# A change to a kernel

A Trainium2 kernel in Tile for eight cores. Each change is traced through the code before it is run; then its result is given, and at the end why.

## The inputs

From the reference program:

~~~python
D_MODEL = 1024
BATCH = 1
SEQ = 256
DEPTH = 2
N_BRANCHES = 4
BRANCH_WIDTH = D_MODEL // N_BRANCHES
MOBA_HEADS = 4
MOBA_HEAD_DIM = BRANCH_WIDTH // MOBA_HEADS
MOBA_BLOCK = 256
MOBA_TOPK = 3
Q_BLOCK = 128
CONV_WIDTH = 3
POOL_WINDOWS = (2, 4, 8, 16)
POOL_GROUP = BRANCH_WIDTH // len(POOL_WINDOWS)
DIFF_HEADS = 4
DIFF_V_DIM = BRANCH_WIDTH // DIFF_HEADS
DIFF_QK_DIM = DIFF_V_DIM // 2
REL_BUCKETS = 32
REL_MAX_DIST = 128
N_ATTN_HEADS = MOBA_HEADS + DIFF_HEADS
N_MIX_SLICES = 10
W_IN_WIDTH = N_MIX_SLICES * BRANCH_WIDTH + N_BRANCHES * D_MODEL
D_FF_DENSE = 2816
N_EXPERTS = 8
TOP_K_EXPERTS = 2
D_FF_EXPERT = 3584
N_DENSE = (DEPTH + 1) // 2
N_MOE = DEPTH // 2
RMS_EPS = 1e-6
SUBLN_EPS = 1e-5
NEG_INF = -1e30
kernel_name = "hybrid_moba_conv_pool_diffattn_moe"
_drawn_inputs = setup_float32
def setup_float32(seed: int = 0) -> dict:
    key = jax.random.key(0)
    ks = jax.random.split(key, 20)
    def nrm(k, shape, scale):
        return jax.random.normal(k, shape, jnp.float32) * scale
    return {
        "x": nrm(ks[0], (BATCH, SEQ, D_MODEL), 1.0),
        "bias_table": nrm(ks[1], (REL_BUCKETS, N_ATTN_HEADS), 0.5),
        "mix_norm_g": 1.0 + nrm(ks[2], (DEPTH, D_MODEL), 0.05),
        "w_in": nrm(ks[3], (DEPTH, D_MODEL, W_IN_WIDTH), D_MODEL ** -0.5),
        "conv_w": nrm(ks[4], (DEPTH, CONV_WIDTH, BRANCH_WIDTH), CONV_WIDTH ** -0.5),
        "pool_w": nrm(ks[5], (DEPTH, len(POOL_WINDOWS), POOL_GROUP, POOL_GROUP), POOL_GROUP ** -0.5),
        "pool_scale": 1.0 + nrm(ks[6], (DEPTH, BRANCH_WIDTH), 0.1),
        "diff_lambda": nrm(ks[7], (DEPTH, 4, DIFF_QK_DIM), 0.1),
        "diff_subln_g": 1.0 + nrm(ks[8], (DEPTH, DIFF_V_DIM), 0.05),
        "branch_proj": nrm(ks[9], (DEPTH, N_BRANCHES, BRANCH_WIDTH, D_MODEL), BRANCH_WIDTH ** -0.5),
        "w_out": nrm(ks[10], (DEPTH, D_MODEL, D_MODEL), D_MODEL ** -0.5),
        "ffn_norm_g": 1.0 + nrm(ks[11], (DEPTH, D_MODEL), 0.05),
        "dense_w1": nrm(ks[12], (N_DENSE, D_MODEL, D_FF_DENSE), D_MODEL ** -0.5),
        "dense_w3": nrm(ks[13], (N_DENSE, D_MODEL, D_FF_DENSE), D_MODEL ** -0.5),
        "dense_w2": nrm(ks[14], (N_DENSE, D_FF_DENSE, D_MODEL), D_FF_DENSE ** -0.5),
        "moe_router": nrm(ks[15], (N_MOE, D_MODEL, N_EXPERTS), D_MODEL ** -0.5),
        "moe_w1": nrm(ks[16], (N_MOE, N_EXPERTS, D_MODEL, D_FF_EXPERT), D_MODEL ** -0.5),
        "moe_w3": nrm(ks[17], (N_MOE, N_EXPERTS, D_MODEL, D_FF_EXPERT), D_MODEL ** -0.5),
        "moe_w2": nrm(ks[18], (N_MOE, N_EXPERTS, D_FF_EXPERT, D_MODEL), D_FF_EXPERT ** -0.5),
        "final_norm_g": 1.0 + nrm(ks[19], (D_MODEL,), 0.05),
    }
def setup_float32(seed=0):
    import zlib
    import numpy as np
    out = dict(_drawn_inputs(seed))
    spreads = {}
    factors = {}
    for name, (base, spread) in spreads.items():
        noise = np.random.default_rng([zlib.crc32(name.encode()), seed]).standard_normal(out[name].shape)
        drawn = base * np.exp(spread * noise) if base else spread * noise
        out[name] = __import__('jax').numpy.asarray(drawn.astype(out[name].dtype))
    for name, factor in factors.items():
        out[name] = (out[name] * factor).astype(out[name].dtype)
    return out
def setup_inputs():
    return {k: jnp.asarray(v).astype(jnp.bfloat16) for k, v in setup_float32(0).items()}
~~~

## The kernel

This version passes the check below. Parts that the changes do not touch are left out, as marked.

~~~python
import math
import numpy as np
import concourse.bass as bass
from concourse import mybir
AX = ("core_a", "core_b", "hbm")
BF = mybir.dt.bfloat16
HF = mybir.dt.float16
F32 = mybir.dt.float32
FR = mybir.dt.float32r
ACT = mybir.ActivationFunctionType
ALU = mybir.AluOpType
X = mybir.AxisListType.X
# ... lines 13 to 15 left out
EPS = 1e-6
SUBLN_EPS = 1e-5
# ... lines 18 to 42 left out
def _tables():
# ... lines 44 to 55 left out
    cst = np.zeros((8, 128, 16), np.float32)
# ... lines 57 to 79 left out
def kernel(tc, ins, outs):
    import ml_dtypes
    nc = tc.nc
    V, S, T, G, SY = nc.vector, nc.scalar, nc.tensor, nc.gpsimd, nc.sync
# ... lines 84 to 92 left out
    KB = 1024
    W0 = 112 * KB
    with tc.sbuf_pool(name="wp", bufs=1) as wp, tc.sbuf_pool(name="cp", bufs=1) as cp, \
# ... lines 96 to 98 left out
        def ps(shape, dtype=F32):
            cnt[0] += 1
            n = 1
            for q in shape[1:]:
                n *= q
            t = pp.tile([128, 2048 // mybir.dt.size(dtype)], dtype, tag="ps", name=f"ps{cnt[0]}")
            v = t[0:shape[0], 0:n]
            if len(shape) == 3:
                v = v.rearrange("p (a b) -> p a b", a=shape[1])
            return v
        def tmp(shape, dtype, tag, pool=None):
            cnt[0] += 1
            return (pool or ap).tile(shape, dtype, tag=tag, name=f"{tag}_{cnt[0]}")
# ... lines 112 to 127 left out
        early, mix, ffn, moe, setup = (region(p) for p in ("early", "mix", "ffn", "moe", "setup"))
        def after(dma, inst):
            tc.add_manual_dep(dma.ins, inst.ins.name, mybir.DependencyInfo(mybir.DependencyClass.Sync, mybir.DependencyReason.DATA), reason="pace")
# ... lines 131 to 135 left out
        S.dma_start(out=c128[:], in_=c128_d[:, :].rearrange("p (a b) -> p a b", a=3))
        ident, tri, flipm = (c128[:, j, :] for j in range(3))
        prm = early([32, 128], BF, "prm")
        V.memset(prm[:], 0.0)
        S.dma_start(out=prm[0:8, :], in_=ins["mix_norm_g"][0].rearrange("(k p) -> k p", p=128))
        ohs = early([33, 512], BF, "ohs")
        G.dma_start(out=ohs[:], in_=oh_d[:, :])
        tcol = early([33, 1], BF, "tcol")
        V.memset(tcol[32:33, :], NEG)
        G.dma_start(out=tcol[0:32, :], in_=ins["bias_table"][:, :])
        prm2 = setup([32, 128], BF, "prm2")
        V.memset(prm2[:], 0.0)
        G.dma_start(out=prm2[1:3, :], in_=ins["ffn_norm_g"][:, :])
        G.dma_start(out=prm2[3:4, :], in_=ins["final_norm_g"][:].rearrange("(a p) -> a p", a=1))
        G.dma_start(out=prm2[4:10, 64:96], in_=ins["conv_w"][:, :, :].rearrange("l i c -> (l i) c"))
        G.dma_start(out=prm2[10:12, 96:128], in_=ins["pool_scale"][:, :])
        G.dma_start(out=prm2[12:14, 0:64], in_=ins["diff_subln_g"][:, :])
        dl = setup([128, 2, 4, 32], BF, "dl")
        G.dma_start(out=dl[:], in_=ins["diff_lambda"][:, :, :].rearrange("l a d -> (l a d)").partition_broadcast(128))
        identh = cp.tile([128, 128], HF, name="identh")
# ... lines 156 to 158 left out
        onesb = cp.tile([128, 128], BF, name="onesb")
# ... lines 160 to 162 left out
        mhalf = cp.tile([128, 2], F32, name="mhalf")
# ... lines 164 to 166 left out
        W = {}
        def w_tile(name, shape, off):
            W[name] = wp.tile(shape, BF, name=name, offset=off)
            return W[name]
        gate_on = [None]
        def ld(out, in_):
            d = SY.dma_start(out=out, in_=in_)
            if gate_on[0] is not None:
                after(d, gate_on[0])
# ... lines 176 to 181 left out
        def load_qkv(l):
            w = ins["w_in"][l].rearrange("(k p) n -> p k n", p=128)
            base = (pid % 4) * 64 + (pid // 4) * 1792
            for j in range(3):
                ld(W[f"wqk{l}"][:, :, 64 * j:64 * j + 64] if j < 2 else W[f"wvp{l}"][:, :, 0:64], w[:, :, bass.ds(base + 256 * j, 64)])
            ld(W[f"wvp{l}"][:, :, 64:128], w[:, :, bass.ds((pid // 2) * 64 + 1536, 64)])
        def load_cv(l):
            w = ins["w_in"][l].rearrange("(k p) n -> p k n", p=128)
            for j in range(3):
                ld(W[f"wcv{l}"][:, :, 32 * j:32 * j + 32], w[:, :, bass.ds(pid * 32 + 768 + 256 * j, 32)])
            ld(W[f"pw{l}"][0:64, :], ins["pool_w"][l, 0])
        def load_g(l, bs):
            w = ins["w_in"][l].rearrange("(k p) n -> p k n", p=128)
            for b in bs:
                ld(W[f"wg{l}"][:, b, :, :], w[:, :, bass.ds(pid * 128 + 2560 + 1024 * b, 128)])
        def load_po(l):
            bp, pj = ins["branch_proj"][l], W[f"pj{l}"]
            for b, p0, h0, nr, nh in ((0, 0, 0, 4, 4), (3, 64, 0, 4, 4), (1, 0, 4, 8, 2), (2, 0, 6, 8, 2)):
                ld(pj[p0:p0 + 16 * nr, h0:h0 + nh, :], bp[b].rearrange("(q h) n -> q h n", h=nh))
            ld(W[f"wo{l}"][:], ins["w_out"][l].rearrange("(p k) n -> p k n", p=128))
        off = mix_tiles(0, W0)
        for nm, shape, n in (("d1", [128, 8, 352], 5632), ("d3", [128, 8, 352], 5632), ("d2", [128, 3, 1024], 6144)):
            w_tile(nm, shape, off)
            off += n
        mix_tiles(1, off)
        cst = cp.tile([128, 16], F32, name="cst")
        xo_b = setup([128, 2, 128], BF, "xo_b")
        PM = wp.tile([128, 2, 256], BF, name="PM", offset=W0 + 55 * KB)
        def first_small():
            SY.dma_start(out=cst[:], in_=cst_d[bass.ds(pid, 1), :, :].rearrange("a p n -> (a p) n"))
            SY.dma_start(out=PM[:], in_=pm_d[bass.ds(pid, 1), :, :].rearrange("a p (i t) -> (a p) i t", i=2))
            SY.dma_start(out=prm2[0:1, :], in_=ins["mix_norm_g"][1:2, bass.ds(pid * 128, 128)])
            SY.dma_start(out=xo_b[:], in_=xv[:, :, bass.ds(pid * 128, 128)])
# ... lines 215 to 226 stand in the diff
        s2 = ins["moe_w2"][0, 0].rearrange("(f p) n -> p f n", p=128)
        def half(which, q, h):
            lst, src, o = ((mw1, s1, 0), (mw2, s2, W0), (mw3, s3, 56 * KB))[which - 1]
            if lst[q] is None:
                shape = [128, 4, 1024] if which == 2 else [128, 8, 512]
                lst[q] = wp.tile(shape, BF, name=f"mw{which}_{q}", offset=o + 8 * KB * q)
            if which == 2:
                ld(lst[q][:, 2 * h:2 * h + 2, :], src[:, 4 * q + 2 * h:4 * q + 2 * h + 2, :])
            else:
                ld(lst[q][:, 4 * h:4 * h + 4, :], src[:, 4 * h:4 * h + 4, 512 * q:512 * q + 512])
        order = [(w, q, h) for q in range(7) for w in (1, 3) for h in range(2)] + [(2, q, h) for q in range(7) for h in range(2)]
        def moe_next(n):
            for _ in range(n):
# ... lines 240 to 245 stand in the diff
                T.matmul(pd, lhsT=identh[:], rhs=src, start=True, stop=True)
        order_guard = tc.manual_schedule(engines={mybir.EngineType.PE, mybir.EngineType.DVE, mybir.EngineType.Activation})
        order_guard.__enter__()
        ss = cp.tile([128, 2], F32, name="ss0")
        junk = early([128, 1024], BF, "junk")
# ... lines 251 to 263 stand in the diff
        V.tensor_copy(brow[:], pb)
        BT = wp.tile([128, 2, 256], BF, name="BT", offset=W0 + 54 * KB)
        bw = brow[0:1, :]
# ... lines 267 to 286 stand in the diff
            return R
        GM1, GF0, GF1, GFIN, CW, PSC, SLN = 0, 1, 2, 3, 4, 10, 12
        par = cp.tile([128, 32], F32, name="par")
        rt = cp.tile([128, 8], F32, name="rt")
        cdg = cp.tile([128, 2, 3, 32], HF, name="cdg")
        gsub = cp.tile([128, 2], F32, name="gsub")
        ls = cp.tile([128, 4], F32, name="ls")
        le = cp.tile([128, 4], F32, name="le")
        neglam = cp.tile([128, 2], F32, name="neglam")
        lamv = cp.tile([128, 2, 2], F32, name="lamv")
        V.memset(lamv[:], 1.0)
        xT = cp.tile([128, 256], F32, name="xT")
        xgo = cp.tile([128, 256], F32, name="xgo")
        gh = cp.tile([128, 4], F32, name="gh")
        lp = setup([128, 4, 32], F32, "lp")
        G.tensor_tensor(lp[:].rearrange("p (l a) d -> p l a d", l=2), dl[:, :, 0::2, :], dl[:, :, 1::2, :], op=ALU.mult)
        def params():
            pt = ps([128, 32], BF)
            T.transpose(pt, prm2[:], ident[0:32, 0:32])
            V.tensor_copy(par[:], pt)
            V.tensor_reduce(ls[:], lp[:], axis=X, op=ALU.add)
            S.activation(le[:], ls[:], ACT.Exp)
            for l in range(2):
                V.tensor_tensor(neglam[:, l:l + 1], le[:, 2 * l + 1:2 * l + 2], le[:, 2 * l:2 * l + 1], op=ALU.subtract)
                V.tensor_scalar(lamv[:, l, 1:2], neglam[:, l:l + 1], -lam_init[l], cst[:, 2:3], op0=ALU.add, op1=ALU.mult)
            for l in range(2):
                V.tensor_scalar(gsub[:, l:l + 1], par[:, SLN + l:SLN + l + 1], cst[:, 5 + l:6 + l], cst[:, 7:8], op0=ALU.mult, op1=ALU.add)
            for j in range(6):
                G.tensor_scalar(cdg[64:96, j // 3, j % 3, :], identh[64:96, 64:96], par[64:96, CW + j:CW + j + 1], None, op0=ALU.mult)
        def params2():
            V.tensor_scalar(gh[:], par[:, 0:4], 0.5, None, op0=ALU.mult)
            px = ps([128, 256], BF)
            for i in range(2):
                T.transpose(px[:, 128 * i:128 * i + 128], xo_b[:, i, :], ident)
            S.copy(out=xT[:], in_=px)
            G.tensor_scalar(xgo[:], xT[:], par[:, GF0:GF0 + 1], None, op0=ALU.mult)
            G.tensor_copy(rt[:], rt_b[:])
        def gather(src, pat="R p f -> S p R f", **kw):
            dst = tmp([128, 8, 256], HF, "gath", gp)
            how = "rearrange" if "p S f" in pat.split("->")[0] else "repeat"
            with tc.collective(replica_groups=RG, shared_outs=[dst[:]], sems=1) as cc:
                inc = cc.remote_dma_broadcast_einops(dst[:], src, remote_sem=cc.sems[0], **{how: pat}, **kw)
                cc.wait_inc(cc.sems[0], inc, acquire=[dst[:]])
            return dst
        def residual(psrc):
            V.scalar_tensor_tensor(xT[:], in0=psrc, scalar=0.5, in1=xT[:], op0=ALU.mult, op1=ALU.add)
        def scaled(out, psrc, gcol):
            return V.scalar_tensor_tensor(out, in0=psrc, scalar=gh[:, gcol:gcol + 1], in1=xgo[:], op0=ALU.mult, op1=ALU.add)
        def prescale(gcol):
            V.tensor_scalar(xgo[:], xT[:], par[:, gcol:gcol + 1], None, op0=ALU.mult)
        def norm_hop(psrc, gcol, gnext):
            xg = tmp([128, 256], HF, "xg")
            scaled(xg[:], psrc, gcol)
            residual(psrc)
            sq = tmp([128, 256], BF, "sq")
            S.activation(sq[:], xT[:], ACT.Square, scale=1.0 / 32)
            pr = ps([128, 2])
            for i in range(2):
                T.matmul(pr[:, i:i + 1], lhsT=sq[:, 128 * i:128 * i + 128], rhs=onesb[:, 0:1], start=True, stop=True)
            warm_pe(xg[:], 10)
            row = tmp([128, 2], F32, "row")
# ... lines 348 to 358 stand in the diff
                i1 = cc.remote_dma_broadcast_einops(xgT[:], xg[:], remote_sem=cc.sems[0], repeat="R p f -> S p R f")
                i2 = cc.remote_dma_broadcast_einops(rows[:], row[:], remote_sem=cc.sems[1], repeat="R p f -> S p R f")
                cc.wait_inc(cc.sems[0], i1, acquire=[xgT[:]])
                cc.wait_inc(cc.sems[1], i2, acquire=[rows[:]])
            prescale(gnext)
            rsum = tmp([128, 2], F32, "rsum")
            V.tensor_reduce(rsum[:], rows[:].rearrange("p r f -> p f r"), axis=X, op=ALU.add)
            rtok = tmp([128, 2], F32, "rtok")
            G.tensor_tensor(rtok[:], rsum[:], mhalf[:], op=ALU.pow)
            return xgT, rtok
        def mixer(l, XG, R, rtok):
            wqk, wvp, wcv, wg, pj, wo, pw = (W[f"{n}{l}"] for n in ("wqk", "wvp", "wcv", "wg", "pj", "wo", "pw"))
# ... lines 371 to 387 stand in the diff
                    T.matmul(sc[i][:, m, :], lhsT=flipm, rhs=BT[:, i, 0:128 * (i + 1)], start=True, stop=False)
                    T.matmul(sc[i][:, m, :], lhsT=Q[:, m, 128 * i:128 * i + 128], rhs=K[:, 0:128 * (i + 1)], start=False, stop=True)
            nm = [mix([128, 2], F32, f"nm{i}") for i in range(2)]
            sm = [mix([128, 2], F32, f"sm{i}") for i in range(2)]
            E = [mix([128, 2, 128], HF, "E0"), mix([128, 2, 256], HF, "E1")]
            for i in (1, 0):
# ... lines 394 to 401 stand in the diff
                    T.matmul(pv[:, i, :], lhsT=XG[:, k, 128 * i:128 * i + 128], rhs=wvp[:, k, :], start=k == 0, stop=k == 7)
# ... lines 403 to 435 stand in the diff
                        T.matmul(pa[1][:, kt, :] if i else pa[0], lhsT=E[i][:, m, 128 * kt:128 * kt + 128], rhs=dm[i][:, m, :], start=m == 0, stop=m == 1)
                if i:
# ... lines 438 to 469 stand in the diff
                V.tensor_scalar(dn[:, i, :], identh[:], rr[:, i:i + 1], None, op0=ALU.mult)
# ... lines 471 to 482 stand in the diff
                incs = [cc.remote_dma_broadcast_einops(Y[:, h0:h1, :], mine[p0:p1, :], remote_sem=sem, repeat="R (p h) f -> S (R p) h f", sizes={"h": nh})
# ... lines 484 to 512 stand in the diff
                T.matmul(pw_, lhsT=wo[:, k, :], rhs=MG[:, k, :], start=k == 0, stop=k == 7)
            return pw_
        def scatter_evac(parts, snd, add=False):
            for h in range(4):
                d = snd[:, 2 * h:2 * h + 2, :]
                if add:
                    r = V.tensor_tensor(d, parts[h], d, op=ALU.add)
                elif h % 2:
                    r = V.tensor_copy(d, parts[h])
                else:
                    r = S.copy(out=d, in_=parts[h])
            return r
        def reduce_hop(snd):
            RV = gather(snd[:], pat="R p S f -> S p R f")
            pr = ps([128, 256])
            for k in range(8):
                T.matmul(pr, lhsT=identh[:], rhs=RV[:, k, :], start=k == 0, stop=k == 7)
            return pr
        XG, rtok = norm_hop(mixer(0, XG, None, rtok), GF0, GM1)
        gT = ffn([128, 3, 256], HF, "gT")
        R = None
        for j in range(3):
            M = 128 if j < 2 else 96
# ... lines 536 to 564 stand in the diff
        residual(pr)
        scaled(xg[:], pr, GF1)
        sqf = moe([128, 256], BF, "sqf")
        S.activation(sqf[:], xT[:], ACT.Square, scale=1.0 / 32)
        xgb = tmp([128, 256], HF, "xg")
        V.tensor_copy(xgb[:], xg[:])
        pt = ps([128, 256], HF)
        pl = ps([128, 2, 16])
        for i in range(2):
            T.matmul(pl[:, i, 0:8], lhsT=xg[:, 128 * i:128 * i + 128], rhs=rt[:], start=True, stop=True)
            T.matmul(pl[:, i, 8:9], lhsT=sqf[:, 128 * i:128 * i + 128], rhs=onesb[:, 0:1], start=True, stop=True)
        for i in range(2):
            T.transpose(pt[:, 128 * i:128 * i + 128], xgb[:, 128 * i:128 * i + 128], identh[:])
        lg = tmp([128, 2, 9], F32, "lg")
        V.tensor_copy(lg[:], pl[:, :, 0:9])
        prescale(GFIN)
        tm = tmp([128, 256], HF, "xg")
        at(S.copy(out=tm[:], in_=pt))
        moe_next(len(order))
        XT = tmp([128, 8, 256], HF, "gath", gp)
        LG = cp.tile([128, 8, 18], F32, name="LG")
        with tc.collective(replica_groups=RG, shared_outs=[XT[:], LG[:]], sems=2) as cc:
            i2 = cc.remote_dma_broadcast_einops(LG[:], lg[:].rearrange("p a b -> p (a b)"), remote_sem=cc.sems[1], repeat="R p f -> S p R f")
            i1 = cc.remote_dma_broadcast_einops(XT[:], tm[:], remote_sem=cc.sems[0], repeat="R p f -> S p R f")
            cc.wait_inc(cc.sems[1], i2, acquire=[LG[:]])
            cc.wait_inc(cc.sems[0], i1, acquire=[XT[:]])
        lgs = cp.tile([128, 2, 9], F32, name="lgs")
        V.tensor_reduce(lgs[:].rearrange("p a b -> p (a b)"), LG[:].rearrange("p r f -> p f r"), axis=X, op=ALU.add)
        rm = cp.tile([128, 2], F32, name="rm")
        V.tensor_scalar(rm[:], lgs[:, :, 8], EPS, None, op0=ALU.add)
        G.tensor_tensor(rm[:], rm[:], mhalf[:], op=ALU.pow)
        m8 = cp.tile([128, 2, 8], F32, name="m8")
# ... lines 597 to 615 stand in the diff
        def sel_tile(c0, n, scal, tag):
            t = tmp([128, 2, n], HF, tag)
            p = pos
            if c0:
                p = tmp([128, 2], F32, tag + "p")
                V.tensor_scalar(p[:], pos[:], -float(c0), None, op0=ALU.add)
            for i in range(2):
                V.tensor_scalar(t[:, i, :], iota[:, 0:n], p[:, i:i + 1], scal[:, i:i + 1], op0=ALU.is_equal, op1=ALU.mult)
            return t
        sel0 = sel_tile(0, CAP, rm, "sel")
        V.tensor_copy(ntok[:], ppos[0:1, 2:3])
        dd = cp.tile([128, 2], F32, name="dd")
        V.tensor_tensor(dd[:], m8[:, :, 1], m8[:, :, 0], op=ALU.subtract)
        V.tensor_tensor(dd[:], dd[:], rm[:], op=ALU.mult)
        ee = cp.tile([128, 2], F32, name="ee")
        S.activation(ee[:], dd[:], ACT.Exp)
        w12 = cp.tile([128, 2, 2], F32, name="w12")
        V.tensor_scalar(w12[:, :, 0], ee[:], 1.0, None, op0=ALU.add)
        V.reciprocal(w12[:, :, 0], w12[:, :, 0])
        V.tensor_tensor(w12[:, :, 1], w12[:, :, 0], ee[:], op=ALU.mult)
        V.tensor_tensor(eq[:], eq[:], w12[:], op=ALU.mult)
        gate = cp.tile([128, 2], F32, name="gate")
        V.tensor_reduce(gate[:], eq[:], axis=X, op=ALU.add)
        def expert_pass(c0, C, sel):
            nf = 512 // C
            HG = mo.tile([128, 8, C], HF, name=f"HG{c0}", offset=8512)
            for h in range(0, 8, nf):
                kk = min(nf, 8 - h)
                ph = ps([128, nf, C])
                for k in range(kk):
                    for i in range(2):
                        T.matmul(ph[:, k, :], lhsT=XT[:, h + k, 128 * i:128 * i + 128], rhs=sel[:, i, :], start=i == 0, stop=i == 1)
                if (h // nf) % 2:
# ... lines 649 to 664 stand in the diff
                p1, p3 = ps([128, nf, C]), ps([128, nf, C])
                for p, w in ((p1, mw1), (p3, mw3)):
                    for j in range(n):
                        q, fo = divmod(f0 + j, 4)
                        for k in range(8):
                            T.matmul(p[:, j, :], lhsT=w[q][:, k, 128 * fo:128 * fo + 128], rhs=HG[:, k, :], start=k == 0, stop=k == 7)
                t = mo.tile([128, nf, C], HF, name=f"mt{c0}_{gi}", offset=10944)
# ... lines 672 to 677 stand in the diff
                py = [ps([128, 512]) for _ in range(2)]
                for f, n in [(f, n) for f in range(26) for n in range(2)] + [(f, n) for n in range(2) for f in (26, 27)]:
                    T.matmul(py[n][0:M, :], lhsT=GT[:, f, a:a + M], rhs=mw2[f // 4][:, f % 4, 512 * n:512 * n + 512], start=f == 0, stop=f == 27)
                for n in range(2):
                    o = 512 * n
                    S.copy(out=Ysb[0:M, o:o + 256], in_=py[n][0:M, 0:256])
                    V.tensor_copy(Ysb[0:M, o + 256:o + 512], py[n][0:M, 256:512])
                Ys.append(Ysb)
            parts = []
            for h in range(4):
                po = ps([128, 2, 256])
                for e in range(2):
                    m = 2 * h + e
                    for ci, (a, M) in enumerate(chunks):
                        T.matmul(po[:, e, :], lhsT=Ys[ci][0:M, 128 * m:128 * m + 128], rhs=selT[ci][0:M, :], start=ci == 0, stop=ci == len(chunks) - 1)
                parts.append(po)
            return parts
        snd = tmp([128, 8, 256], HF, "gath", gp)
        scatter_evac(expert_pass(0, CAP, sel0), snd)
# ... lines 697 to 703 stand in the diff
        sqf = tmp([128, 256], BF, "sq")
        S.activation(sqf[:], xT[:], ACT.Square, scale=1.0 / 32)
        pt = ps([128, 256], HF)
        pl = ps([128, 2])
        for i in range(2):
            T.transpose(pt[:, 128 * i:128 * i + 128], xgb[:, 128 * i:128 * i + 128], identh[:])
        for i in range(2):
            T.matmul(pl[:, i:i + 1], lhsT=sqf[:, 128 * i:128 * i + 128], rhs=onesb[:, 0:1], start=True, stop=True)
        tm = tmp([128, 256], HF, "xg")
        S.copy(out=tm[:], in_=pt)
        lg = tmp([128, 2], F32, "lgf")
        V.tensor_scalar(lg[:], pl, EPS / 8, None, op0=ALU.add)
        XT2 = tmp([128, 8, 256], HF, "gath", gp)
        LG2 = cp.tile([128, 8, 2], F32, name="LG2")
        with tc.collective(replica_groups=RG, shared_outs=[XT2[:], LG2[:]], sems=2) as cc:
            i2 = cc.remote_dma_broadcast_einops(LG2[:], lg[:], remote_sem=cc.sems[1], repeat="R p f -> S p R f")
            i1 = cc.remote_dma_broadcast_einops(XT2[:], tm[:], remote_sem=cc.sems[0], repeat="R p f -> S p R f")
            cc.wait_inc(cc.sems[1], i2, acquire=[LG2[:]])
            cc.wait_inc(cc.sems[0], i1, acquire=[XT2[:]])
        l2 = cp.tile([128, 2], F32, name="l2")
        V.tensor_reduce(l2[:], LG2[:].rearrange("p r f -> p f r"), axis=X, op=ALU.add)
        rf = cp.tile([128, 2], F32, name="rf")
        G.tensor_tensor(rf[:], l2[:], mhalf[:], op=ALU.pow)
        fin = mo.tile([128, 2, 8, 128], BF, name="fin", offset=0)
        x2v = XT2[:].rearrange("p r (i d) -> p i r d", i=2)
        V.tensor_scalar(fin[:, 0], x2v[:, 0], rf[:, 0:1], None, op0=ALU.mult)
        V.tensor_scalar(fin[:, 1], x2v[:, 1], rf[:, 1:2], None, op0=ALU.mult)
# ... lines 731 to 733 left out
~~~

## The check

Each version is built for the chip and then run in the instruction-level simulator with its race detector on. The run must end, and the outputs must be finite and agree with the reference within bounds. A version can fail by a data race, a semaphore race, a deadlock, NaN or inf, wrong values, a read of memory that it has not written, or a refusal by the build. The simulator fills memory that was never written with NaN and refuses most reads of bytes that still belong to an earlier tile. Tile gives a tile its slot at its first write; tiles of one tag take their slots in the order in which the code first writes them, while other ready work may be reordered; a deadlock over slots is found when the kernel is built.

## Change 1, to the kernel above

~~~diff
--- before.py
+++ after.py
@@ -215,12 +215,13 @@
         load_qkv(0)
         first_small()
         load_cv(0)
-        load_g(0, range(4))
+        load_g(0, (1, 2, 0, 3))
         load_po(0)
         SY.dma_start(out=iota[:], in_=iota_d[:, :])
         SY.dma_start(out=rt_b[:], in_=ins["moe_router"][0])
-        for nm, src in (("d1", "dense_w1"), ("d3", "dense_w3")):
+        def load_d13(nm, src):
             ld(W[nm][:], ins[src][0].rearrange("(k p) n -> p k n", p=128))
+        load_d13("d1", "dense_w1")
         mw1, mw3, mw2 = [None] * 7, [None] * 7, [None] * 7
         s1 = ins["moe_w1"][0, 0].rearrange("(k p) n -> p k n", p=128)
         s3 = ins["moe_w3"][0, 0].rearrange("(k p) n -> p k n", p=128)
@@ -240,6 +241,23 @@
                 half(*order.pop(0))
         def at(inst):
             gate_on[0] = inst
+        def loads_A(l):
+            if l == 0:
+                load_d13("d3", "dense_w3")
+                ld(W["d2"][0:96, 2, :], ins["dense_w2"][0, 256:352])
+            else:
+                moe_next(2)
+        def loads_B(l):
+            if l == 0:
+                ld(W["d2"][:, 0:2, :], ins["dense_w2"][0, 0:256].rearrange("(k p) n -> p k n", p=128))
+            else:
+                moe_next(1)
+        def loads_C():
+            load_qkv(1)
+            load_cv(1)
+            load_g(1, (1, 2, 0, 3))
+        def loads_D():
+            load_po(1)
         def warm_pe(src, n):
             pd = ps([128, 256])
             for _ in range(n):
@@ -251,13 +269,22 @@
         for i in range(2):
             S.activation(junk[:], xin[:, i, :], ACT.Square, scale=1.0 / 32, accum_out=ss[:, i:i + 1])
         px = [ps([128, 512], BF).rearrange("p (k t) -> p k t", k=2) for _ in range(4)]
+        g0 = cp.tile([128, 8], F32, name="g0")
         for i in range(2):
             for k in range(8):
                 T.transpose(px[k // 2][:, k % 2, 128 * i:128 * i + 128], xin[:, i, 128 * k:128 * k + 128], ident)
-        pt = ps([128, 8], BF)
-        T.transpose(pt, prm[0:8, :], ident[0:8, 0:8])
-        g0 = cp.tile([128, 8], F32, name="g0")
-        V.tensor_copy(g0[:], pt)
+            if i == 0:
+                pt = ps([128, 8], BF)
+                T.transpose(pt, prm[0:8, :], ident[0:8, 0:8])
+                V.tensor_copy(g0[:], pt)
+        rtok = tmp([128, 2], F32, "rtok")
+        G.tensor_scalar(rtok[:], ss[:], EPS, -0.5, op0=ALU.add, op1=ALU.pow)
+        XG = tmp([128, 8, 256], HF, "gath", gp)
+        for k in range(8):
+            if k in (2, 4, 7):
+                S.activation(XG[:, k, :], px[k // 2][:, k % 2, :], ACT.Copy, scale=g0[:, k:k + 1])
+            else:
+                V.tensor_scalar(XG[:, k, :], px[k // 2][:, k % 2, :], g0[:, k:k + 1], None, op0=ALU.mult)
         pb = ps([1, 512])
         T.matmul(pb, lhsT=tcol[:], rhs=ohs[:], start=True, stop=True)
         brow = early([1, 512], BF, "brow")
@@ -267,20 +294,12 @@
         for i in (1, 0):
             n = 128 * (i + 1)
             G.dma_start(out=BT[:, i, 0:n], in_=bass.AP(tensor=bw.tensor, offset=bw.offset + 128 - 128 * i, ap=[list(bw.ap[0]), [1, 128], [1, n]]))
-        rtok = tmp([128, 2], F32, "rtok")
-        V.tensor_scalar(ss[:], ss[:], EPS, None, op0=ALU.add)
-        G.tensor_tensor(rtok[:], ss[:], mhalf[:], op=ALU.pow)
-        XG = tmp([128, 8, 256], HF, "gath", gp)
-        for k in range(8):
-            if k in (2, 4, 7):
-                S.activation(XG[:, k, :], px[k // 2][:, k % 2, :], ACT.Copy, scale=g0[:, k:k + 1])
-            else:
-                V.tensor_scalar(XG[:, k, :], px[k // 2][:, k % 2, :], g0[:, k:k + 1], None, op0=ALU.mult)
         def bcast(rtok):
             dg = tmp([128, 2, 128], FR, "dg")
             pR = ps([128, 256])
+            V.tensor_scalar(dg[:, 0, :], ident, rtok[:, 0:1], None, op0=ALU.mult)
+            S.activation(dg[:, 1, :], ident, ACT.Copy, scale=rtok[:, 1:2])
             for i in range(2):
-                V.tensor_scalar(dg[:, i, :], ident, rtok[:, i:i + 1], None, op0=ALU.mult)
                 T.matmul(pR[:, 128 * i:128 * i + 128], lhsT=onesr[:], rhs=dg[:, i, :], start=True, stop=True)
             R = tmp([128, 256], F32, "R")
             S.copy(out=R[:], in_=pR)
@@ -348,11 +367,9 @@
             gC = V.tensor_scalar(row[:], pr, EPS / 8, None, op0=ALU.add)
             at(gC)
             if gcol == GF0:
-                load_g(1, (1, 2, 3))
-                load_po(1)
-                moe_next(2)
+                loads_C()
             else:
-                moe_next(8)
+                moe_next(7)
             xgT = tmp([128, 8, 256], HF, "gath", gp)
             rows = tmp([128, 8, 2], F32, "rows")
             with tc.collective(replica_groups=RG, shared_outs=[xgT[:], rows[:]], sems=2) as cc:
@@ -371,17 +388,19 @@
             mine = tmp([128, 256], HF, "mine")
             pq = ps([128, 256])
             for k in range(8):
-                m0 = T.matmul(pq, lhsT=wqk[:, k, :], rhs=XG[:, k, :], start=k == 0, stop=k == 7)
-            if R is None:
-                R = bcast(rtok)
+                T.matmul(pq, lhsT=wqk[:, k, :], rhs=XG[:, k, :], start=k == 0, stop=k == 7)
             pc = ps([96, 256])
             for k in range(8):
+                if k == 4 * l:
+                    R = bcast(rtok)
                 T.matmul(pc, lhsT=wcv[:, k, :], rhs=XG[:, k, :], start=k == 0, stop=k == 7)
             Q = mix([64, 2, 256], HF, "Q")
             K = mix([64, 256], HF, "K")
             V.tensor_tensor(K[:], pq[64:128], R[64:128, :], op=ALU.mult)
             for m in range(2):
                 V.scalar_tensor_tensor(Q[:, m, :], in0=pq[0:64], scalar=cst[0:64, m:m + 1], in1=R[0:64, :], op0=ALU.mult, op1=ALU.mult)
+            if l == 0:
+                params()
             sc = [ps([128, 2, 128]), ps([128, 2, 256])]
             for i in (1, 0):
                 for m in range(2):
@@ -394,8 +413,6 @@
                 V.tensor_reduce(nm[i][:], sc[i], axis=X, op=ALU.max, negate=True)
                 for m in range(2):
                     S.activation(E[i][:, m, :], sc[i][:, m, :], ACT.Exp, bias=nm[i][:, m:m + 1], accum_out=sm[i][:, m:m + 1])
-            if l == 0:
-                params()
             pv = ps([128, 2, 128])
             for i in range(2):
                 for k in range(8):
@@ -403,33 +420,35 @@
             cv = mix([96, 3, 256], F32, "cv")
             u = mix([96, 258], HF, "u")
             G.memset(u[64:96, 0:2], 0.0)
-            for j in (2, 0, 1):
+            for j in (2, 0):
                 V.tensor_tensor(cv[64:96, j, :], pc[32 * j:32 * j + 32], R[32 * j:32 * j + 32, :], op=ALU.mult)
-            VP = mix([128, 2, 128], HF, "VP")
             G.tensor_tensor(u[64:96, 2:258], cv[64:96, 2, :], cv[64:96, 0, :], op=ALU.mult)
             th = mix([128, 4, 256], HF, "th")
-            def gates(h):
-                pg = ps([128, 2, 256])
+            pg = [ps([128, 2, 256])]
+            todo = [(g, b, k) for g in range(2) for b in range(2) for k in range(8)]
+            def fill(n):
+                for _ in range(min(n, len(todo))):
+                    g, b, k = todo.pop(0)
+                    if g == 1 and len(pg) == 1:
+                        pg.append(ps([128, 2, 256]))
+                    T.matmul(pg[g][:, b, :], lhsT=wg[:, ((1, 2), (0, 3))[g][b], k, :], rhs=XG[:, k, :], start=k == 0, stop=k == 7)
+            def gate_act(g):
+                z = mix([128, 2, 256], F32, f"z{g}")
                 for b in range(2):
-                    for k in range(8):
-                        T.matmul(pg[:, b, :], lhsT=wg[:, 2 * h + b, k, :], rhs=XG[:, k, :], start=k == 0, stop=k == 7)
-                return pg
-            def gate_act(h, pg):
-                z = mix([128, 2, 256], F32, f"z{h}")
-                for b in range(2):
-                    V.tensor_tensor(z[:, b, :], pg[:, b, :], R[:], op=ALU.mult)
-                S.activation(th[:, 2 * h:2 * h + 2, :], z[:], ACT.Tanh, scale=0.5)
-            pg0 = gates(0)
+                    V.tensor_tensor(z[:, b, :], pg[g][:, b, :], R[:], op=ALU.mult)
+                S.activation(th[:, 2 * g:2 * g + 2, :], z[:], ACT.Tanh, scale=0.5)
+            fill(8)
             rs = [mix([128, 2], F32, f"rs{i}") for i in range(2)]
             dm = [mix([128, 2, 128], HF, f"dm{i}") for i in range(2)]
             pa = [ps([128, 128]), ps([128, 2, 128])]
             AT = [mix([128, 128], HF, "AT0"), mix([128, 2, 128], HF, "AT1")]
+            VP = mix([128, 2, 128], HF, "VP")
+            for i in range(2):
+                S.activation(VP[:, i, :], pv[:, i, :], ACT.Copy, scale=rtok[:, i:i + 1])
             for i in (1, 0):
                 V.reciprocal(rs[i][:], sm[i][:])
-                V.tensor_tensor(rs[i][:], rs[i][:], lamv[:, l, :], op=ALU.mult)
                 for m in range(2):
-                    V.tensor_scalar(dm[i][:, m, :], identh[:], rs[i][:, m:m + 1], None, op0=ALU.mult)
-                V.tensor_scalar(VP[:, 1 - i, :], pv[:, 1 - i, :], rtok[:, 1 - i:2 - i], None, op0=ALU.mult)
+                    V.tensor_scalar(dm[i][:, m, :], identh[:], rs[i][:, m:m + 1], lamv[:, l, m:m + 1], op0=ALU.mult, op1=ALU.mult)
             for i in (1, 0):
                 for kt in range(i + 1):
                     for m in range(2):
@@ -438,32 +457,33 @@
                     S.copy(out=AT[1][:], in_=pa[1])
                 else:
                     V.tensor_copy(AT[0][:], pa[0])
-            po = ps([128, 2, 64])
+            V.tensor_tensor(cv[64:96, 1, :], pc[32:64], R[32:64, :], op=ALU.mult)
             pl = ps([64, 256])
             for i in range(2):
                 T.matmul(pl, lhsT=VP[:, i, 64:128], rhs=PM[:, i, :], start=i == 0, stop=i == 1)
+            po = ps([128, 2, 64])
             T.matmul(po[:, 1, :], lhsT=AT[1][:, 0, :], rhs=VP[:, 0, 0:64], start=True, stop=False)
             T.matmul(po[:, 1, :], lhsT=AT[1][:, 1, :], rhs=VP[:, 1, 0:64], start=False, stop=True)
             T.matmul(po[:, 0, :], lhsT=AT[0][:], rhs=VP[:, 0, 0:64], start=True, stop=True)
-            plb = mix([64, 256], HF, "plb")
-            S.copy(out=plb[:], in_=pl)
             pcv = ps([128, 256])
             for j in range(3):
                 T.matmul(pcv[64:96], lhsT=cdg[64:96, l, j, :], rhs=u[64:96, j:j + 256], start=j == 0, stop=j == 2, tile_position=(64, 64))
+            plb = mix([64, 256], HF, "plb")
+            S.copy(out=plb[:], in_=pl)
             so = mix([128, 2], F32, "so")
             jk = mix([128, 64], BF, "jk")
             for i in (1, 0):
                 S.activation(jk[:], po[:, i, :], ACT.Square, scale=0.125, accum_out=so[:, i:i + 1])
+            rr = mix([128, 2], F32, "rr")
+            G.tensor_scalar(rr[:], so[:], SUBLN_EPS, cst[:, 8:9], op0=ALU.add, op1=ALU.pow)
             on = mix([128, 2, 64], HF, "on")
             V.tensor_copy(on[:], po)
             V.tensor_tensor(mine[64:96, :], pcv[64:96], cv[64:96, 1, :], op=ALU.mult)
-            V.tensor_scalar(so[:], so[:], SUBLN_EPS, None, op0=ALU.add)
-            rr = mix([128, 2], F32, "rr")
-            G.tensor_tensor(rr[:], so[:], cst[:, 8:10], op=ALU.pow)
+            fill(3)
             py = ps([128, 256])
             T.matmul(py[96:128], lhsT=pw[0:64, :], rhs=plb[:], start=True, stop=True, tile_position=(0, 96))
             S.activation(mine[96:128, :], py[96:128], ACT.Copy, scale=par[96:128, PSC + l:PSC + l + 1])
-            warm_pe(AT[1][:].rearrange("p a b -> p (a b)"), 10)
+            fill(8)
             dn = mix([128, 2, 128], HF, "dn")
             pn = ps([64, 256])
             for i in range(2):
@@ -471,12 +491,7 @@
                 T.matmul(pn[:, 128 * i:128 * i + 128], lhsT=on[:, i, :], rhs=dn[:, i, :], start=True, stop=True)
             gA = V.tensor_scalar(mine[0:64, :], pn, gsub[0:64, l:l + 1], None, op0=ALU.mult)
             at(gA)
-            if l == 0:
-                ld(W["d2"][:, 0:2, :], ins["dense_w2"][0, 0:256].rearrange("(k p) n -> p k n", p=128))
-                ld(W["d2"][0:96, 2, :], ins["dense_w2"][0, 256:352])
-                load_qkv(1)
-            else:
-                moe_next(2)
+            loads_A(l)
             Y = tmp([128, 8, 256], HF, "gath", gp)
             parts = ((64, 96, 4, 6, 2), (96, 128, 6, 8, 2), (0, 64, 0, 4, 4))
             with tc.collective(replica_groups=RG, shared_outs=[Y[:]], sems=3) as cc:
@@ -484,29 +499,31 @@
                         for sem, (p0, p1, h0, h1, nh) in zip(cc.sems, parts)]
                 for sem, inc, (_, _, h0, h1, _) in zip(cc.sems, incs, parts):
                     cc.wait_inc(sem, inc, acquire=[Y[:, h0:h1, :]])
+            fill(32)
+            gate_act(0)
+            gate_act(1)
             if l == 0:
                 params2()
-            pg1 = gates(1)
-            gate_act(0, pg0)
-            gate_act(1, pg1)
             pps = [ps([128, 2, 256]) for _ in range(2)]
-            for b, (p0, p1, hs) in enumerate(((0, 64, range(4)), (0, 128, (4, 5)), (0, 128, (6, 7)), (64, 128, range(4)))):
+            def proj(b, slot, p0, p1, hs):
                 for h in hs:
-                    T.matmul(pps[b // 2][:, b % 2, :], lhsT=pj[p0:p1, h, :], rhs=Y[p0:p1, h, :], start=h == hs[0], stop=h == hs[-1], tile_position=(p0, 0))
+                    T.matmul(pps[slot // 2][:, slot % 2, :], lhsT=pj[p0:p1, h, :], rhs=Y[p0:p1, h, :], start=h == hs[0], stop=h == hs[-1], tile_position=(p0, 0))
             mm = mix([128, 4, 256], HF, "mm")
-            for h in range(2):
+            m2 = mix([128, 3, 256], HF, "m2")
+            def weigh(h):
                 V.scalar_tensor_tensor(mm[:, 2 * h:2 * h + 2, :], in0=th[:, 2 * h:2 * h + 2, :], scalar=1.0, in1=pps[h], op0=ALU.add, op1=ALU.mult)
-            m2 = mix([128, 2, 256], HF, "m2")
-            V.tensor_tensor(m2[:], mm[:, 0:2, :], mm[:, 2:4, :], op=ALU.add)
+                V.tensor_tensor(m2[:, h, :], mm[:, 2 * h, :], mm[:, 2 * h + 1, :], op=ALU.add)
+            proj(1, 0, 0, 128, (4, 5))
+            proj(2, 1, 0, 128, (6, 7))
+            weigh(0)
+            proj(0, 2, 0, 64, range(4))
+            proj(3, 3, 64, 128, range(4))
+            weigh(1)
             mg = tmp([128, 256], HF, "mg")
             gB = V.tensor_tensor(mg[:], m2[:, 0, :], m2[:, 1, :], op=ALU.add)
             at(gB)
-            if l == 0:
-                load_cv(1)
-                load_g(1, (0,))
-            else:
-                moe_next(2)
-            warm_pe(mg[:], 13)
+            loads_B(l)
+            warm_pe(XG[:, 0, :], 18)
             MG = gather(mg[:], pat="R (p h) f -> S (R p) h f", sizes={"h": 8})
             pw_ = ps([128, 256])
             for k in range(8):
@@ -536,29 +553,36 @@
             pa = ps([128, 2, 256])
             for w, d in enumerate(("d1", "d3")):
                 for k in range(8):
+                    if j == 0 and w == 1 and k == 4:
+                        R = bcast(rtok)
                     T.matmul(pa[0:M, w, :], lhsT=W[d][:, k, 128 * j:128 * j + M], rhs=XG[:, k, :], start=k == 0, stop=k == 7)
-                if R is None:
-                    R = bcast(rtok)
             z = ffn([128, 2, 256], F32, f"z{j}")
-            for w in range(2):
-                V.tensor_tensor(z[0:M, w, :], pa[0:M, w, :], R[0:M, :], op=ALU.mult)
             t = ffn([128, 256], F32, f"tf{j}")
+            V.tensor_tensor(z[0:M, 0, :], pa[0:M, 0, :], R[0:M, :], op=ALU.mult)
             S.activation(t[0:M, :], z[0:M, 0, :], ACT.Tanh, scale=0.5)
+            V.tensor_tensor(z[0:M, 1, :], pa[0:M, 1, :], R[0:M, :], op=ALU.mult)
             V.scalar_tensor_tensor(t[0:M, :], in0=t[0:M, :], scalar=1.0, in1=z[0:M, 0, :], op0=ALU.add, op1=ALU.mult)
             V.tensor_tensor(gT[0:M, j, :], t[0:M, :], z[0:M, 1, :], op=ALU.mult)
-        parts = []
-        for h in range(4):
-            po = ps([128, 2, 256])
+        parts = [ps([128, 2, 256]) for _ in range(4)]
+        def w2mm(h, js):
             for e in range(2):
                 m = 2 * h + e
-                for j in range(3):
+                for j in js:
                     M = 128 if j < 2 else 96
-                    T.matmul(po[:, e, :], lhsT=W["d2"][0:M, j, 128 * m:128 * m + 128], rhs=gT[0:M, j, :], start=j == 0, stop=j == 2)
-            parts.append(po)
+                    T.matmul(parts[h][:, e, :], lhsT=W["d2"][0:M, j, 128 * m:128 * m + 128], rhs=gT[0:M, j, :], start=j == 0, stop=j == 2)
+        for h in range(3):
+            for e in range(2):
+                m = 2 * h + e
+                T.matmul(parts[h][:, e, :], lhsT=W["d2"][:, 0, 128 * m:128 * m + 128], rhs=gT[:, 0, :], start=True, stop=False)
+                T.matmul(parts[h][:, e, :], lhsT=W["d2"][:, 1, 128 * m:128 * m + 128], rhs=gT[:, 1, :], start=False, stop=False)
         snd = tmp([128, 8, 256], HF, "gath", gp)
-        at(scatter_evac(parts, snd))
-        moe_next(1)
-        warm_pe(snd[:, 7, :], 18)
+        for h in range(4):
+            w2mm(h, (2,) if h < 3 else range(3))
+            d = snd[:, 2 * h:2 * h + 2, :]
+            ev = V.tensor_copy(d, parts[h]) if h % 2 else S.copy(out=d, in_=parts[h])
+        at(ev)
+        loads_D()
+        warm_pe(XG[:, 0, :], 15)
         XG, rtok = norm_hop(reduce_hop(snd), GM1, GF1)
         pr = mixer(1, XG, None, rtok)
         xg = moe([128, 256], F32, "xgf")
@@ -597,19 +621,19 @@
         ix = cp.tile([128, 2, 8], mybir.dt.uint32, name="ix")
         for i in range(2):
             V.max(out=m8[:, i, :], in_=lgs[:, i, 0:8])
+        for i in range(2):
             V.max_index(out=ix[:, i, :], in_max=m8[:, i, :], in_values=lgs[:, i, 0:8])
         eq = cp.tile([128, 2, 2], F32, name="eq")
         V.tensor_scalar(eq[:], ix[:, :, 0:2], cst[:, 4:5], None, op0=ALU.is_equal)
+        eqb = cp.tile([128, 2, 2], BF, name="eqb")
+        V.tensor_copy(eqb[:], eq[:])
         mask = cp.tile([128, 2], F32, name="mask")
         V.tensor_reduce(mask[:], eq[:], axis=X, op=ALU.add)
-        maskb = cp.tile([128, 2], BF, name="maskb")
-        V.tensor_copy(maskb[:], mask[:])
         ppos = ps([128, 4])
-        T.matmul(ppos[:, 0:1], lhsT=tri, rhs=maskb[:, 0:1], start=True, stop=True)
-        T.matmul(ppos[:, 1:2], lhsT=onesb[:], rhs=maskb[:, 0:1], start=True, stop=False)
-        T.matmul(ppos[:, 1:2], lhsT=tri, rhs=maskb[:, 1:2], start=False, stop=True)
-        T.matmul(ppos[:, 2:3], lhsT=onesb[:], rhs=maskb[:, 0:1], start=True, stop=False)
-        T.matmul(ppos[:, 2:3], lhsT=onesb[:], rhs=maskb[:, 1:2], start=False, stop=True)
+        for o, ws in enumerate(((tri, None), (onesb[:], tri), (onesb[:], onesb[:]))):
+            mms = [(w, i, j) for i, w in enumerate(ws) if w is not None for j in range(2)]
+            for q, (w, i, j) in enumerate(mms):
+                T.matmul(ppos[:, o:o + 1], lhsT=w, rhs=eqb[:, i, j:j + 1], start=q == 0, stop=q == len(mms) - 1)
         pos = cp.tile([128, 2], F32, name="pos")
         V.tensor_tensor(pos[:], ppos[:, 0:2], mask[:], op=ALU.mult)
         ntok = cp.tile([1, 1], mybir.dt.int32, name="ntok")
@@ -649,16 +673,17 @@
                     V.tensor_copy(HG[:, h:h + kk, :], ph[:, 0:kk, :])
                 else:
                     S.copy(out=HG[:, h:h + kk, :], in_=ph[:, 0:kk, :])
-            selg = sel_tile(c0, C, gate, f"selg{c0}")
             chunks = [(a, min(128, C - a)) for a in range(0, C, 128)]
             selT = []
-            for a, n in chunks:
-                pst = ps([128, 256], HF)
-                for i in range(2):
-                    T.transpose(pst[0:n, 128 * i:128 * i + 128], selg[:, i, a:a + n], identh[:])
-                t = tmp([128, 256], HF, f"selT{c0}_{a}")
-                S.copy(out=t[0:n, :], in_=pst[0:n, :])
-                selT.append(t)
+            def make_selT():
+                selg = sel_tile(c0, C, gate, f"selg{c0}")
+                for a, n in chunks:
+                    pst = ps([128, 256], HF)
+                    for i in range(2):
+                        T.transpose(pst[0:n, 128 * i:128 * i + 128], selg[:, i, a:a + n], identh[:])
+                    t = tmp([128, 256], HF, f"selT{c0}_{a}")
+                    S.copy(out=t[0:n, :], in_=pst[0:n, :])
+                    selT.append(t)
             GT = mo.tile([128, 28, C], HF, name=f"GT{c0}", offset=0)
             groups = [(f, min(nf, 28 - f)) for f in range(0, 28, nf)]
             for gi, (f0, n) in enumerate(groups):
@@ -672,6 +697,8 @@
                 S.activation(t[:, 0:n, :], p1[:, 0:n, :], ACT.Tanh, scale=0.5)
                 V.scalar_tensor_tensor(t[:, 0:n, :], in0=t[:, 0:n, :], scalar=1.0, in1=p1[:, 0:n, :], op0=ALU.add, op1=ALU.mult)
                 V.tensor_tensor(GT[:, f0:f0 + n, :], t[:, 0:n, :], p3[:, 0:n, :], op=ALU.mult)
+                if gi == 1:
+                    make_selT()
             Ys = []
             for ci, (a, M) in enumerate(chunks):
                 Ysb = mo.tile([128, 1024], HF, name=f"Ysb{c0}_{ci}", offset=8512) if ci == 0 else tmp([24, 1024], HF, "Ysb1")
@@ -697,7 +724,14 @@
         nreg = nc.values_load(ntok[0:1, 0:1], min_val=0, max_val=256)
         with tc.If(nreg > CAP):
             scatter_evac(expert_pass(CAP, 256 - CAP, sel_tile(CAP, 256 - CAP, rm, "selo")), snd, add=True)
-        pr = reduce_hop(snd)
+        RV = gather(snd[:], pat="R p S f -> S p R f")
+        r4 = mo.tile([128, 4, 256], HF, name="r4", offset=0)
+        V.tensor_tensor(r4[:], RV[:, 0:4, :], RV[:, 4:8, :], op=ALU.add)
+        r2 = mo.tile([128, 2, 256], F32, name="r2", offset=2048)
+        V.tensor_tensor(r2[:], r4[:, 0:2, :], r4[:, 2:4, :], op=ALU.add)
+        pr = tmp([128, 256], F32, "R")
+        V.tensor_tensor(pr[:], r2[:, 0, :], r2[:, 1, :], op=ALU.add)
+        pr = pr[:]
         xgb = tmp([128, 256], HF, "xg")
         residual(pr)
         scaled(xgb[:], pr, GFIN)
~~~

### Trace

1. The hunks, in order.
 - Loads: `load_g` order becomes (1, 2, 0, 3). d1 stays early; d3, d2, layer-1 weights and three of the moe halves move into `loads_A` to `loads_D`.
 - Startup: `pt` moves between the two transpose rounds. `rtok` is one GpSimd add-then-pow. `XG` is written before `pb`.
 - `bcast`: `dg` is split over Vector and Scalar.
 - `norm_hop`: different load counts.
 - `mixer`: `bcast` inside the `pc` loop, `params()` earlier, `VP` on Scalar, `lamv` in `dm`, gates streamed through `fill`, new `pps` slots, `m2` of three planes.
 - Dense ffn: `bcast` inside the d3 loop; `parts` accumulated in two rounds.
 - Router: `eqb` replaces `maskb`.
 - Expert: `make_selT` after group 1.
 - End: Vector adds over `RV` replace the identity matmuls.

2. Loads. Does every weight get written before use? `load_d13("d3", …)` and `d2[0:96, 2, :]` come in `loads_A(0)`, and `d2[:, 0:2, :]` in `loads_B(0)`, both inside mixer 0 and before the ffn. `loads_C` runs in `norm_hop` with GM1 or GF0. The printed call is `norm_hop(mixer(0…), GF0, GM1)`, so qkv, cv and g of layer 1 are loaded there. `loads_D` loads pj and wo before mixer 1. The moe halves are drained by `moe_next(len(order))`. All the names are bound before they are called.

3. Startup. `rtok` reads `ss`, which the two Square activations write through `accum_out`; (ss + EPS)^-0.5 equals the former two-step form if `mhalf` is -0.5 (its fill is left out). GpSimd reads only SBUF here, as the Trainium skill's PSUM page demands. `g0` is written by `V.tensor_copy(g0[:], pt)` before the XG loop. Banks: four `px`, `pt`, `pb` make six, and the `px` are now released sooner.

4. `bcast`. `dg[:, 0, :]` is written by Vector, `dg[:, 1, :]` by Scalar, and each is read by its own matmul. In mixer 0, `k == 4 * l` fires at k = 0; in mixer 1 at k = 4. R exists before `K` reads it. `pR` is another tile than `pc`, hence another bank, so its start does not touch the open `pc` group.

5. `params()` before the scores: `par`, `lamv`, `gsub`, `cdg` all precede their readers (`dm` reads `lamv`, `pcv` reads `cdg`). `rr` is now one `G.tensor_scalar` with `cst[:, 8:9]` as exponent, where the old form used 8:10 as the two exponents. The values stand in omitted lines, but 8:9 was one of those exponents, and both columns served the same purpose.

6. `fill`, by hand. `todo` holds 32 entries. fill(8) completes g0 b0. fill(3) does k = 0..2 of b1. fill(8) does k = 3..7 of b1 and k = 0..2 of g1 b0, allocating the second tile. fill(32) does the remaining 13. Does a start cut an open group in its bank? b0 is complete when b1 starts; g1 is in its own tile. Within g1, b0 reaches k = 7 before b1 starts. It closes.

 Slots: while `pa` is written, `pc`, `pv`, `pg[0]` and two `pa` stay live, with `sc` already read by Exp. Later `pg[0]`, `pl`, `po`, `pcv`, `py`, `pg[1]`, `pn` make seven at most. Each earlier release comes from an instruction placed before the write that needs it. No cycle is seen.

7. Gate mapping. Group 0 holds branches (1, 2), group 1 holds (0, 3). `proj(1, 0…)`, `proj(2, 1…)`, `proj(0, 2…)`, `proj(3, 3…)` use the same positions, so `th` and `pps` agree. `m2` planes 0 and 1 are written by `weigh` and read by `mg`; plane 2 is never read.

8. Row tiles in `pps[1]`. `proj(0, 2, 0, 64, …)` writes from rows 0–63, and immediately after it `proj(3, 3, 64, 128, …)` writes from rows 64–127, both into one bank. The old order put two full-height projections between them and used different tiles. The Trainium skill's page on PSUM says that two TensorE writes from different row tiles into one bank × quadrant can collide. Here it is the last h = 3 matmul of branch 0 beside the first of branch 3, each 256 columns. Queue order starts them in sequence but does not keep them apart. This is a real hazard on the chip; whether it becomes an error depends on overlap and on whether the detector models row tiles, which no printed line settles. It stays open as a possible bank conflict.

9. Dense ffn, first round. A `parts[h]` tile is `[128, 2, 256]` float32, 2 × 256 × 4 = 2048 bytes, exactly one bank. For h = 0 the queue is:
 - e = 0: `gT[:, 0, :]`, `start=True, stop=False`, columns 0–255; then `gT[:, 1, :]`, `start=False, stop=False`.
 - e = 1: `start=True` on columns 256–511; then `start=False`.
 
 Does the e = 1 start harm the open e = 0 group? The Trainium skill's page on the PSUM buffer states that a first matmul clears the written bits of the whole 2 KiB bank on the quadrants it writes, not only its own columns. Output M is 128, so all four quadrants are cleared. After the round, columns 0–255 keep their sums, with bits clear; columns 256–511 have bits set.

10. Second round. `w2mm(h, (2,))` for h = 0: j = 2, so `start=j == 0` is False. For e = 0 the bits are clear, so `W["d2"][0:96, 2, …]` times `gT[0:96, 2, :]` overwrites the sum of j = 0 and 1. For e = 1 the bits are set and it adds correctly. The same holds for h = 1 and 2. For h = 3, `range(3)` runs j = 0, 1, 2 of e = 0 to the end before e = 1 starts, so it is right.

 Damaged planes: m = 0, 2, 4. Each keeps 96 of 352 hidden columns. `ev` copies them to `snd`, the gather sends m to core m, and `reduce_hop` sums eight such partials, so three eighths of the model columns lose 256/352 of the dense ffn. Could another write set the bits between the rounds? `w2mm(0, (2,))` is the next write to that bank; PE order is manual. Scalar and Vector do not set bits. It does not close: every schedule overwrites. The values stay finite.

11. Remaining places. The router's `ppos` groups run to completion one column at a time: 2, 4, 4 matmuls, and summing `eqb` columns equals the mask. `make_selT` fills `selT` at gi = 1, before `Ys` and `parts`. At the end `r4` takes 4 × 256 × 2 = 2048 bytes and `r2` begins at 2048; `pr` is an SBUF tile, legal as `in0` of the Vector operations. `warm_pe(XG[:, 0, :], 15)` reads XG ahead of the gather that could reuse its slot.

12. Weighing. Step 8 is met earlier, in mixer 0, but is only possible on what is printed. Steps 9–10 are certain: the e = 1 start wipes the bits of the still open e = 0 group, and the third term replaces two thirds of the sum. On a chip no error is raised by the rule; there the dense output, and with it the routing and everything after, is wrong. The forecast is wrong finite values, with a bank conflict as the second candidate.

Verdict before the run: it gives wrong values (chance of passing: 6 in 100).

### Result

The version was refused by the build.

~~~text
AssertionError: tensor_scalar on nc.gpsimd: op0=add and op1=pow must each be one of bypass, add, subtract, mult, max, min, is_equal, is_gt, is_ge, is_le, is_lt, the Pool engine's TENSOR_SCALAR op set (neuron-cc: NCC_IXCG966 "Instruction engine check failed (Pool)"; a bit-vector op pair is a Vector-engine-only form there, NCC_IBIR766). not_equal and the bit-vector ops run on nc.vector.tensor_scalar; divide, pow, mod and abs_max on neither engine's tensor_scalar
~~~

## Trying a fix

The message refuses a `nc.gpsimd` `tensor_scalar` whose ops are add and pow, because pow is outside the Pool set and is on neither engine's `tensor_scalar`. The change wrote this pair twice: for `rtok` from `ss` at startup, and for `rr` from `so` in `mixer`. The message fits both and gives no line. The passing kernel raised to a power only with `G.tensor_tensor`. So add and pow must be two instructions; keeping both on GpSimd leaves them off Vector, as the change intended. Steps 9 and 10 name a separate fault behind the refusal: in `parts[h]`, the e = 1 start clears the bits of the open e = 0 group. The patch prefills only e = 0 and starts e = 1 after its j = 2 matmul, so one group at a time is open in a bank.

~~~diff
--- before.py
+++ after.py
@@ -279,5 +279,6 @@
                 V.tensor_copy(g0[:], pt)
         rtok = tmp([128, 2], F32, "rtok")
-        G.tensor_scalar(rtok[:], ss[:], EPS, -0.5, op0=ALU.add, op1=ALU.pow)
+        G.tensor_scalar(ss[:], ss[:], EPS, None, op0=ALU.add)
+        G.tensor_tensor(rtok[:], ss[:], mhalf[:], op=ALU.pow)
         XG = tmp([128, 8, 256], HF, "gath", gp)
         for k in range(8):
@@ -476,5 +477,6 @@
                 S.activation(jk[:], po[:, i, :], ACT.Square, scale=0.125, accum_out=so[:, i:i + 1])
             rr = mix([128, 2], F32, "rr")
-            G.tensor_scalar(rr[:], so[:], SUBLN_EPS, cst[:, 8:9], op0=ALU.add, op1=ALU.pow)
+            G.tensor_scalar(so[:], so[:], SUBLN_EPS, None, op0=ALU.add)
+            G.tensor_tensor(rr[:], so[:], cst[:, 8:10], op=ALU.pow)
             on = mix([128, 2, 64], HF, "on")
             V.tensor_copy(on[:], po)
@@ -568,12 +570,11 @@
             for e in range(2):
                 m = 2 * h + e
-                for j in js:
+                for j in (js if e == 0 else range(3)):
                     M = 128 if j < 2 else 96
                     T.matmul(parts[h][:, e, :], lhsT=W["d2"][0:M, j, 128 * m:128 * m + 128], rhs=gT[0:M, j, :], start=j == 0, stop=j == 2)
         for h in range(3):
-            for e in range(2):
-                m = 2 * h + e
-                T.matmul(parts[h][:, e, :], lhsT=W["d2"][:, 0, 128 * m:128 * m + 128], rhs=gT[:, 0, :], start=True, stop=False)
-                T.matmul(parts[h][:, e, :], lhsT=W["d2"][:, 1, 128 * m:128 * m + 128], rhs=gT[:, 1, :], start=False, stop=False)
+            m = 2 * h
+            T.matmul(parts[h][:, 0, :], lhsT=W["d2"][:, 0, 128 * m:128 * m + 128], rhs=gT[:, 0, :], start=True, stop=False)
+            T.matmul(parts[h][:, 0, :], lhsT=W["d2"][:, 1, 128 * m:128 * m + 128], rhs=gT[:, 1, :], start=False, stop=False)
         snd = tmp([128, 8, 256], HF, "gath", gp)
         for h in range(4):
~~~

Both powers use the `G.tensor_tensor` form that the passing kernel built, with single-op adds before them and no new tile. Each of the eight dense planes now sums j = 0, 1, 2 without another start in its bank: 24 matmuls, as before. The PSUM tile count is unchanged. What remains is a fault the refusal hid, such as slot order, or the adjacent row tiles of step 8; neither has been run yet. A pass is more likely than not. Chance of passing: 77 in 100.

The patched version failed with a data race.

~~~text
concourse.bass_interp.WorkerRaceCondition: Worker process crashed during simulation: 1 (exit code 1), 2 (exit code 1), 3 (exit code 1), 4 (exit code 1), 5 (exit code 1), 6 (exit code 1), 7 (exit code 1), 8 (exit code 1)
Worker 1 raised bass_rust.PsumBankConflict: PSUM bank conflict (core 0): PE WRITE(ps67_471) and the earlier PE WRITE(ps67_471) both use PSUM bank 5, partitions 0-31, and nothing orders them: the earlier instruction is PE instruction #238 and engine PE is only synchronized with PE instructions through #192. PSUM collision: two Tensor Engine matmuls from different row tiles (stationary operands at SBUF partitions 0 and 64, tiling mode 64x128) write the same PSUM bank quadrant (partitions 0-127 and 0-127) without ordering. The PE array runs different row tiles of one tiling mode concurrently; on  [cut]
[cut]
~~~

### A second try, on top of the first

The build no longer refuses the version, so the first cause held; the fault of step 8 now shows, before the dense sums are checked. Worker 1 reports for core 0 two PE writes of `ps67_471` in bank 5, row tiles 0 and 64, mode 64x128; the earlier is #238, with PE synchronized only through #192; the message is cut after that. `proj(0, 2, 0, 64, …)` and `proj(3, 3, 64, 128, …)` match: slots 2 and 3 are both `pps[1]`. The old slots put branch 0 in `pps[0]` and branch 3 in `pps[1]`; the change's slots joined them. Tile adds only queue order. The repair gives each of these two row tiles its own bank: branch 3 takes a third tile and `weigh` reads plane by plane. The order of projections, gates and sums stays.

~~~diff
--- before.py
+++ after.py
@@ -507,5 +507,5 @@
             if l == 0:
                 params2()
-            pps = [ps([128, 2, 256]) for _ in range(2)]
+            pps = [ps([128, 2, 256]) for _ in range(3)]
             def proj(b, slot, p0, p1, hs):
                 for h in hs:
@@ -514,5 +514,7 @@
             m2 = mix([128, 3, 256], HF, "m2")
             def weigh(h):
-                V.scalar_tensor_tensor(mm[:, 2 * h:2 * h + 2, :], in0=th[:, 2 * h:2 * h + 2, :], scalar=1.0, in1=pps[h], op0=ALU.add, op1=ALU.mult)
+                for q in range(2):
+                    src = pps[2][:, 0, :] if h + q == 2 else pps[h][:, q, :]
+                    V.scalar_tensor_tensor(mm[:, 2 * h + q, :], in0=th[:, 2 * h + q, :], scalar=1.0, in1=src, op0=ALU.add, op1=ALU.mult)
                 V.tensor_tensor(m2[:, h, :], mm[:, 2 * h, :], mm[:, 2 * h + 1, :], op=ALU.add)
             proj(1, 0, 0, 128, (4, 5))
@@ -520,5 +522,5 @@
             weigh(0)
             proj(0, 2, 0, 64, range(4))
-            proj(3, 3, 64, 128, range(4))
+            proj(3, 4, 64, 128, range(4))
             weigh(1)
             mg = tmp([128, 256], HF, "mg")
~~~

Slot 4 is plane 0 of `pps[2]`, so branches 0 and 3 write different banks; `weigh(1)` reads `pps[1]` plane 0 and `pps[2]` plane 0, and `mm` plane 3 still meets branch 3's gate. Each mixer uses one PSUM tile more, after both `gate_act` calls have read `pg`, so three projection tiles should fit. The extra rotation could disturb slots, and the code after this point has not yet been shown to be right. Chance of passing: 82 in 100.

The patched version passed the check.

The run confirms that the checker accepts the patched version, which was not run on a chip. The patch cures the three faults and adds no ordering. It gives up the early e = 1 matmuls (six of twelve) and takes one more PSUM tile per mixer. `weigh(0)` was split too, though branches 1 and 2 could have kept one instruction. No run tested the dense-sum hunk alone, so its need is not proven by a run.

## Why change 1 failed

The rule that stops the build comes from the message: `pow` is not in GpSimd's `tensor_scalar` op set, nor in Vector's. Before the change an add on Vector came first, and a `G.tensor_tensor(..., op=ALU.pow)` did the rest.

The first run showed a second fault. Two matmuls from different row tiles of one tiling mode may run at the same time, so their writes to one bank and quadrant need an order that queue order does not give. Before the change, separate `pps` tiles kept branches 0 and 3 apart.

On a chip. The build refuses this version, so no program exists and nothing reaches a chip.

The trace in hindsight. Steps 3 and 5 went wrong. Each met a new `G.tensor_scalar` with `op1=ALU.pow` and checked only the algebra and the order of the readers, step 3 also the memory; whether that op belongs to that instruction on GpSimd was never asked. The printed kernel gave a hint, not a proof: its printed `pow` lines, such as `G.tensor_tensor(rtok[:], rsum[:], mhalf[:], op=ALU.pow)`, use `tensor_tensor`, with the epsilon added separately on Vector.

Step 8 named the bank conflict and left it open; the first run settled it, since the detector does model row tiles. Step 12 ranked it below the dense sums, though it comes earlier in mixer 0.

By the Trainium skill's page on PSUM the reasoning of steps 9 and 10 stands. No run shows it, because the first try changed those lines before any version got as far as a program.

Two smaller slips remain. Step 2 says that `loads_C` runs with GM1 or GF0, but `if gcol == GF0:` runs it for GF0 alone. Step 12 forecast wrong finite values, while the version was refused before any value was computed.

To carry over. When a change puts a new op or pair of ops into one `tensor_scalar`, check each op against the list that the builder allows for that instruction on that engine, before checking the arithmetic.
